# A change to a kernel

A Trainium2 kernel in Tile for eight cores. Each change is traced through the code before it is run; then its result is given, and at the end why.

## The inputs

From the reference program:

~~~python
D_MODEL = 2048
BATCH = 1
SEQ = 256
DEPTH = 1
PLE_DIM = 256
EPS = 1e-6
GM_CHUNK = 128
GM_GROUP_DIM = 128
GM_GROUPS = D_MODEL // 256
GM_WIDTH = GM_GROUPS * GM_GROUP_DIM
DN_HEAD_DIM = 128
DN_HEADS = D_MODEL // DN_HEAD_DIM
DN_WIDTH = DN_HEADS * DN_HEAD_DIM
DN_CONV = 4
DN_CHUNK = 64
D_FF = ((-(-(8 * D_MODEL) // 3) + 255) // 256) * 256
IN_SIZES = (2 * GM_WIDTH, 3 * DN_WIDTH, DN_WIDTH, DN_HEADS, DN_HEADS, 2 * D_MODEL)
IN_WIDTH = sum(IN_SIZES)
IN_SPLIT_POINTS = tuple(int(c) for c in np.cumsum(IN_SIZES)[:-1])
kernel_name = "hybrid_gmlp_gated_deltanet_block"
~~~

The reference program's inputs, by name, type and shape, before any split over the cores:

~~~text
x: bfloat16 [1, 256, 2048]
p: bfloat16 [1, 1, 256, 256]
norm_mix: bfloat16 [1, 2048]
w_in: bfloat16 [1, 2048, 14368]
gm_v_norm: bfloat16 [1, 1024]
gm_w_s: bfloat16 [1, 8, 128, 128]
gm_b_s: bfloat16 [1, 8, 128]
dn_conv_w: bfloat16 [1, 4, 6144]
dn_a_log: bfloat16 [1, 16]
dn_dt_bias: bfloat16 [1, 16]
dn_out_norm: bfloat16 [1, 128]
w_branch_a: bfloat16 [1, 1024, 2048]
w_branch_b: bfloat16 [1, 2048, 2048]
w_out: bfloat16 [1, 2048, 2048]
norm_ffn: bfloat16 [1, 2048]
w_gate_up: bfloat16 [1, 2048, 11264]
w_down: bfloat16 [1, 5632, 2048]
ple_norm: bfloat16 [1, 2048]
w_ple_gate: bfloat16 [1, 2048, 2048]
w_ple_proj: bfloat16 [1, 256, 2048]
norm_final: bfloat16 [2048]
~~~

## The kernel

This version passes the check below. Parts that the changes do not touch are left out, as marked.

~~~python
import numpy as np
import ml_dtypes
from concourse import mybir
import concourse.bass as bass
F16 = mybir.dt.float16
F32 = mybir.dt.float32
BF = mybir.dt.bfloat16
ACT = mybir.ActivationFunctionType
ALU = mybir.AluOpType
EPS = 1e-6
ALL = ("core_a", "core_b", "hbm")
GROUPS = [list(range(8))]
DFF = 5632
FC = DFF // 8
def input_shard_spec():
    return {
        "gm_v_norm": (None, ALL),
        "gm_w_s": (None, ALL, None, None),
        "gm_b_s": (None, ALL, None),
        "dn_a_log": (None, ALL),
        "dn_dt_bias": (None, ALL),
        "w_branch_a": (None, None, ALL),
# ... lines 23 to 44 left out
def kernel(tc, ins, outs):
    nc = tc.nc
    out = outs[0]
    pid = nc.partition_id()
    vpid = pid
    V, S, G, T = nc.vector, nc.scalar, nc.gpsimd, nc.tensor
# ... lines 51 to 55 left out
    with es:
        P = es.enter_context(tc.sbuf_pool(name="main", bufs=1))
        W2 = es.enter_context(tc.sbuf_pool(name="work2", bufs=2))
        MM = es.enter_context(tc.psum_pool(name="mm", bufs=2))
        DN = es.enter_context(tc.psum_pool(name="dn", bufs=5))
        TP = es.enter_context(tc.psum_pool(name="tp", bufs=1))
        WR = es.enter_context(tc.sbuf_pool(name="ring", bufs=10))
# ... lines 63 to 65 left out
        PA = stage_a.__enter__()
        def ring(shape, dt, name):
            return WR.tile(shape, dt, name=name, tag="w")
        def x8(shape, dt, name):
            return X8.tile(shape, dt, name=name, tag="x")
        def y4(shape, dt, name):
            return Y4.tile(shape, dt, name=name, tag="y")
        def mm_ps(name):
            return MM.tile([128, 512], F32, name=name, tag="mm")
        def dn_ps(name, shape, dt=F32):
            return DN.tile(shape, dt, name=name, tag="dn")
        def tp_ps(name, shape, dt=F16):
            return TP.tile(shape, dt, name=name, tag="tp")
        w_in = ins["w_in"][0].rearrange("(k p) n -> p k n", p=128)
        x_d = ins["x"][0].rearrange("(t p) d -> p t d", p=128)
        x_sb = x8([128, 2, 2048], BF, "x_sb")
        for t in range(2):
            for c in range(2):
                nc.sync.dma_start(out=x_sb[:, t, c * 1024 : c * 1024 + 1024], in_=x_d[:, t, c * 1024 : c * 1024 + 1024])
        nm = lambda a, r: a.rearrange("(r f) -> r f", f=128)
        prma = PA.tile([16, 128], BF, name="prma")
        nc.sync.dma_start(out=prma[:], in_=nm(ins["norm_mix"][0], 16))
        prmb = PA.tile([30, 128], BF, name="prmb")
        bulk = []
        def load(dst, src, throttle=False):
            ins_ = nc.sync.dma_start(out=dst, in_=src)
            if throttle:
                tc.add_manual_dep(
                    ins_.ins, bulk[-3].ins.name,
                    mybir.DependencyInfo(mybir.DependencyClass.Sync, mybir.DependencyReason.DATA),
                    reason="bulk loads in flight",
                )
            bulk.append(ins_)
        def wcols(name, base, n, split=2):
            t = ring([128, 16, n], BF, name)
            step = 16 // split
            for k in range(0, 16, step):
                load(t[:, k : k + step, :], w_in[:, k : k + step, bass.ds(pid * n + base, n)])
            return t
        def small(dst, src):
            nc.sync.dma_start(out=dst, in_=src)
        wba = PA.tile([128, 16, 32], BF, name="wba")
        load(wba[:], w_in[:, :, 10240:10272])
        wk = wcols("wk", 4096, 256, 4)
        cw = ins["dn_conv_w"][0].rearrange("j (s f) -> (j s) f", s=3)
        small(prmb[0:12, :], cw[:, bass.ds(pid * 256, 128)])
        small(prmb[12:24, :], cw[:, bass.ds(pid * 256 + 128, 128)])
        alog = PA.tile([128, 2], BF, name="alog")
        dtb = PA.tile([128, 2], BF, name="dtb")
        small(alog[:], ins["dn_a_log"][0:1, :].to_broadcast([128, 2]))
        small(dtb[:], ins["dn_dt_bias"][0:1, :].to_broadcast([128, 2]))
        small(prmb[24:26, :], nm(ins["norm_ffn"][0], 2))
        small(prmb[26:28, :], nm(ins["ple_norm"][0], 2))
        small(prmb[28:29, :], nm(ins["gm_v_norm"][0], 1))
        small(prmb[29:30, :], nm(ins["dn_out_norm"][0], 1))
        c32 = P.tile([128, 384], F32, name="c32")
        load(c32[:], c32_d[:])
        c16 = P.tile([128, 8 * 128], F16, name="c16")
        load(c16[:], c16_d[:])
        wq = wcols("wq", 2048, 256)
        wv = wcols("wv", 6144, 256)
        wz = wcols("wz", 8192, 256)
        wgm = ring([128, 16, 256], BF, "wgm")
        for base, o in ((1024, 0), (0, 128)):
            for k in (0, 8):
                load(wgm[:, k : k + 8, o : o + 128], w_in[:, k : k + 8, bass.ds(pid * 128 + base, 128)])
        ws_sb = PA.tile([128, 128], BF, name="ws_sb")
        small(ws_sb[:], ins["gm_w_s"][0, 0])
        bs_bc = PA.tile([128, 128], BF, name="bs_bc")
        small(bs_bc[:], ins["gm_b_s"][0].to_broadcast([128, 128]))
        wga = wcols("wga", 10272, 256)
        wgb = wcols("wgb", 12320, 256)
        wba_a = ring([128, 8, 256], BF, "w_bra")
        load(wba_a[:], ins["w_branch_a"][0].rearrange("(k p) n -> p k n", p=128))
        wba_b = ring([128, 16, 256], BF, "w_brb")
        wb_v = ins["w_branch_b"][0].rearrange("(k p) n -> p k n", p=128)
        for k in (0, 8):
            load(wba_b[:, k : k + 8, :], wb_v[:, k : k + 8, :])
        wout = ring([128, 16, 256], BF, "w_out")
        wo_v = ins["w_out"][0].rearrange("(k p) n -> p k n", p=128)
        for k in (0, 8):
            load(wout[:, k : k + 8, :], wo_v[:, k : k + 8, :])
        wgu_v = ins["w_gate_up"][0].rearrange("(k p) n -> p k n", p=128)
        wgu = []
        FCH = [(0, 256), (256, 256), (512, 192)]
        wgu = {}
        for f0, fn, kn in ((0, 256, 8), (256, 448, 4)):
# ... lines 153 to 167 left out
            if f0 == 0:
                x_own = P.tile([128, 2, 256], BF, name="x_own")
                load(x_own[:], x_d[:, :, bass.ds(pid * 256, 256)])
                pT_in = P.tile([128, 2, 256], BF, name="p_sb")
                load(pT_in[:], ins["p"][0, 0].rearrange("(t p) d -> p t d", p=128))
                wpp = P.tile([128, 2, 256], BF, name="w_pp")
                load(wpp[:], ins["w_ple_proj"][0].rearrange("(k p) n -> p k n", p=128))
                gfin = P.tile([128, 256], BF, name="gfin")
# ... lines 176 to 181 left out
        m_lvl = [c16[:, 256 + 128 * l : 384 + 128 * l] for l in range(6)]
        warm = tp_ps("warm", [128, 512], F32)
        wsrc = P.tile([128, 512], BF, name="wsrc")
        V.memset(wsrc[:], 1.0)
        for _ in range(14):
            T.matmul(warm[:], lhsT=wsrc[:, 0:128], rhs=wsrc[:], start=True, stop=True)
        from concourse.masks import make_identity
        idb = P.tile([128, 128], BF, name="idb")
        make_identity(nc, idb[:])
        idh = P.tile([128, 128], F16, name="idh")
        V.tensor_copy(idh[:], idb[:])
        onesb = P.tile([128, 128], BF, name="onesb")
        V.memset(onesb[:], 1.0)
        mhalf = P.tile([128, 16], F32, name="mhalf")
        V.memset(mhalf[:], -0.5)
        ones32 = P.tile([128, 16], F32, name="ones32")
        V.memset(ones32[:], 1.0)
        tl0 = P.tile([128, 1], F32, name="tl0")
        S.activation(tl0[:], mhalf[:, 0:1], ACT.Softplus)
        def bc(ap, n):
            return ap.to_broadcast([128, n])
        def rstd(ss, n, d, name, scale=1.0):
            t = W2.tile([128, n], F32, name="rs_t", tag=f"rs_t{n}")
            q = 1.0 / (scale * scale)
            V.tensor_scalar(out=t[:], in0=ss, scalar1=q / d, scalar2=q * EPS, op0=ALU.mult, op1=ALU.add)
            r = P.tile([128, n], F32, name=name)
            G.tensor_tensor(out=r[:], in0=t[:], in1=mhalf[:, :n], op=ALU.pow)
            return r
        vn = PA.tile([128, 2, 4, 128], F16, name="vn")
        V.memset(vn[:], 0.0)
        qdz = PA.tile([128, 2, 2, 2, 128], F16, name="qdz")
        V.memset(qdz[:], 0.0)
        g_mix = P.tile([128, 16], F32, name="g_mix")
        ppa = tp_ps("ppa", [128, 16], BF)
        T.transpose(ppa[:], prma[:], idb[0:16, 0:16])
        V.tensor_copy(g_mix[:], ppa[:])
        xs = x8([128, 2, 2048], F16, "xs")
        hT = x8([128, 16, 256], F16, "hT")
        xsj = xs[:].bitcast(BF)
        def after(inst, other, reason="activation table groups"):
            tc.add_manual_dep(
                inst.ins, other.ins.name,
                mybir.DependencyInfo(mybir.DependencyClass.NoSync, mybir.DependencyReason.DATA),
                reason=reason,
            )
        scaled, last_t = [], []
        for t in range(2):
            ss = W2.tile([128, 3], F32, name="xss", tag="xss")
            S.activation(xsj[:, t, :1024], x_sb[:, t, :1024], ACT.Square, accum_out=ss[:, 0:1])
            if t == 0:
                S.activation(xsj[:, t, 1024:1536], x_sb[:, t, 1024:1536], ACT.Square, accum_out=ss[:, 1:2])
                V.scalar_tensor_tensor(
                    out=xsj[:, t, 1536:], in0=x_sb[:, t, 1536:], scalar=1.0, in1=x_sb[:, t, 1536:],
                    op0=ALU.mult, op1=ALU.mult, accum_out=ss[:, 2:3],
                )
            else:
                S.activation(xsj[:, t, 1024:], x_sb[:, t, 1024:], ACT.Square, accum_out=ss[:, 1:2])
            st = W2.tile([128, 1], F32, name="xst", tag="xst")
            V.tensor_reduce(out=st[:], in_=ss[:, : 3 - t], axis=mybir.AxisListType.X, op=ALU.add)
            r = rstd(st[:], 1, 2048, f"xr{t}")
            scaled.append(V.tensor_scalar(out=xs[:, t, :], in0=x_sb[:, t, :], scalar1=r[:, 0:1], scalar2=None, op0=ALU.mult))
        for t in range(2):
            for kk in range(0, 16, 8):
                ps = dn_ps("xT", [128, 8, 128], F16)
                for k in range(8):
                    lt_ = T.transpose(ps[:, k, :], xs[:, t, (kk + k) * 128 : (kk + k + 1) * 128], idh[:])
                ev = V.tensor_tensor(
                    out=hT[:, kk : kk + 5, t * 128 : (t + 1) * 128], in0=ps[:, 0:5, :],
                    in1=g_mix[:, kk : kk + 5].unsqueeze(2).to_broadcast([128, 5, 128]), op=ALU.mult,
                )
                if t == 0 and kk == 8:
                    after(ev, scaled[1], "both halves scaled first")
                for k in range(5, 8):
                    S.activation(
                        hT[:, kk + k, t * 128 : (t + 1) * 128], ps[:, k, :], ACT.Copy,
                        scale=g_mix[:, kk + k : kk + k + 1],
                    )
            if t == 0:
                for _ in range(3):
                    after(T.matmul(warm[:], lhsT=wsrc[:, 0:128], rhs=wsrc[:], start=True, stop=True), lt_, "between transposes")
        def proj_fm(w, c0, n=256):
            ps = mm_ps("pfm")
            for k in range(16):
                T.matmul(ps[:, :n], lhsT=w[:, k, c0 : c0 + 128], rhs=hT[:, k, :], start=(k == 0), stop=(k == 15))
            return ps
        run = {}
        def open_run(dsts, n):
            run["with"] = tc.collective(replica_groups=GROUPS, shared_outs=dsts, sems=n)
            run["cc"] = run["with"].__enter__()
            run["sems"] = list(run["cc"].sems)
        def close_run():
            run["with"].__exit__(None, None, None)
        def allgather(dst, src, pattern, **how):
            sem = run["sems"].pop(0)
            inc = run["cc"].remote_dma_broadcast_einops(dst, src, remote_sem=sem, **(how or {"repeat": pattern}))
            run["cc"].wait_inc(sem, inc, acquire=[dst])
        def alltoall(dst, src, pattern):
            allgather(dst, src, None, rearrange=pattern)
        ya_all = y4([128, 8, 256], F16, "ya_all")
        yb_all = [y4([128, 8, 2, 128], F16, f"yb_all{t}") for t in range(2)]
        vss_all = P.tile([128, 8, 2], F32, name="vss_all")
        mT_all_ = x8([128, 2, 8, 2, 128], F16, "mT_all")
        mT_all = [mT_all_[:, t] for t in range(2)]
        x1_all_ = x8([128, 2, 2, 8, 128], F16, "x1_all")
        x1_all = [[x1_all_[:, t, m] for m in range(2)] for t in range(2)]
        x1s_all = [P.tile([128, 8, 1], F32, name=f"x1s_all{t}") for t in range(2)]
# ... lines 288 to 291 left out
        prmT = P.tile([128, 30], F32, name="prmT")
        ppb = tp_ps("ppb", [128, 30], BF)
        T.transpose(ppb[:], prmb[:], idb[0:30, 0:30])
        V.tensor_copy(prmT[:], ppb[:])
        g_gmv = prmT[:, 28:29]
        g_dno = P.tile([128, 1], F32, name="g_dno")
        V.tensor_scalar(out=g_dno[:], in0=prmT[:, 29:30], scalar1=0.5, scalar2=None, op0=ALU.mult)
        diag = PA.tile([128, 24, 128], BF, name="diag")
        pre = PA.tile([128, 6, 260], F16, name="pre")
        V.memset(pre[:, :, 0:3], 0.0)
        act6 = PA.tile([128, 6, 256], F16, name="act6")
        sq = PA.tile([128, 4, 256], BF, name="sq")
        def conv_diag(sidx):
            for h in range(2):
                for j in range(4):
                    q = h * 12 + j * 3 + sidx
                    (G if sidx == 2 else V).tensor_scalar(
                        out=diag[:, q, :], in0=idb[:], scalar1=prmT[:, q : q + 1], scalar2=None, op0=ALU.mult
                    )
        def conv_in(sidx, h, w):
            ti = sidx * 2 + h
            ps = proj_fm(w, h * 128)
            if sidx == 1:
                V.tensor_copy(pre[:, ti, 3:259], ps[:, :256])
            else:
                S.copy(pre[:, ti, 3:259], ps[:, :256])
        def conv(sidx, h):
            ti = sidx * 2 + h
            pc = mm_ps("pconv")[:, :256]
            for j in range(4):
                T.matmul(
                    pc, lhsT=diag[:, h * 12 + j * 3 + sidx, :], rhs=pre[:, ti, j : j + 256],
                    start=(j == 0), stop=(j == 3),
                )
            th = W2.tile([128, 256], F32, name="cth", tag="cth")
            after(S.activation(th[:], pc, ACT.Tanh, scale=0.5), first_sp)
            V.scalar_tensor_tensor(out=act6[:, ti, :], in0=th[:], scalar=1.0, in1=pc, op0=ALU.add, op1=ALU.mult)
            if sidx < 2:
                V.tensor_tensor(out=sq[:, ti, :], in0=act6[:, ti, :], in1=act6[:, ti, :], op=ALU.mult)
        pba = dn_ps("pba", [128, 2, 32])
        for t in range(2):
            for k in range(16):
                T.matmul(
                    pba[:, t, :], lhsT=hT[:, k, t * 128 : (t + 1) * 128], rhs=wba[:, k, :],
                    start=(k == 0), stop=(k == 15),
                )
        sm = lambda name: PA.tile([128, 2, 2], F32, name=name)
        zz, bb, gg = sm("zz"), sm("bb"), sm("gg")
        V.tensor_tensor(
            out=zz[:], in0=pba[:, :, bass.ds(vpid * 2 + 16, 2)], in1=dtb[:].unsqueeze(1).to_broadcast([128, 2, 2]), op=ALU.add
        )
        first_sp = S.activation(zz[:], zz[:], ACT.Softplus)
        V.tensor_copy(bb[:], pba[:, :, bass.ds(vpid * 2, 2)])
        ea = PA.tile([128, 2], F32, name="ea")
        after(S.activation(ea[:], alog[:], ACT.Exp), first_sp)
        V.scalar_tensor_tensor(
            out=gg[:], in0=zz[:], scalar=-1.0, in1=ea[:].unsqueeze(1).to_broadcast([128, 2, 2]),
# ... lines 349 to 360 left out
        gcs = PA.tile([128, 8], F32, name="gcs")
        V.tensor_copy(gcs[:], pg[:])
        decm = PA.tile([128, 4, 128], F32, name="decm")
# ... lines 364 to 369 left out
        G.tensor_tensor(out=decm[:], in0=decm[:], in1=m_strict.unsqueeze(1).to_broadcast([128, 4, 128]), op=ALU.mult)
        dec = PA.tile([128, 4, 128], F32, name="dec")
# ... lines 372 to 378 left out
        beta = PA.tile([128, 4], F32, name="beta")
        V.tensor_scalar(out=beta[:], in0=tb[:].rearrange("p t h -> p (t h)"), scalar1=1.0, scalar2=0.5, op0=ALU.add, op1=ALU.mult)
        bhalf = PA.tile([128, 4], F32, name="bhalf")
        V.tensor_scalar(out=bhalf[:], in0=beta[:], scalar1=0.5, scalar2=None, op0=ALU.mult)
        def l2(s):
            pn = dn_ps("pn", [128, 2, 2])
            for t in range(2):
                for h in range(2):
                    T.matmul(pn[:, t, h : h + 1], lhsT=sq[:, 2 * s + h, t * 128 : (t + 1) * 128], rhs=onesb[:, 0:1], start=True, stop=True)
            nt = PA.tile([128, 4], F32, name=f"nt{s}")
            scale = 128.0 if s == 0 else 1.0
            V.tensor_scalar(out=nt[:], in0=pn[:].rearrange("p t h -> p (t h)"), scalar1=4.0 * EPS, scalar2=scale, op0=ALU.add, op1=ALU.mult)
            return nt
        conv(1, 0)
        conv(1, 1)
        kbg = PA.tile([128, 4, 128], F16, name="kbg")
        ktl = PA.tile([128, 4, 128], F16, name="ktl")
        vb = PA.tile([128, 4, 128], F16, name="vb")
        M = PA.tile([128, 4, 128], F16, name="M")
        Y = PA.tile([128, 4, 128], F16, name="Y")
        Ml = [PA.tile([128, 4, 128], F16, name=f"Ml{l}") for l in range(5)]
        qkT = PA.tile([128, 4, 128], F16, name="qkT")
        X = [PA.tile([128, 4, 128], F16, name=f"X{i}") for i in range(2)]
        Xt = [PA.tile([128, 4, 128], F16, name=f"Xt{i}") for i in range(2)]
        W1 = PA.tile([128, 4, 128], F16, name="W1")
        nwT = PA.tile([128, 4, 128], F16, name="nwT")
        Sst = [PA.tile([128, 2, 128], F16, name=f"Sst{i}") for i in range(2)]
        on = PA.tile([128, 4, 128], F16, name="on")
        yb = [P.tile([128, 2, 128], F16, name=f"yb{t}") for t in range(2)]
        nk = l2(1)
        rc = PA.tile([128, 4], F32, name="rc")
        V.reciprocal(rc[:], nk[:])
        bn = PA.tile([128, 4], F32, name="bn")
# ... lines 412 to 419 left out
        for t in range(2):
            a2 = slice(2 * t, 2 * t + 2)
            mb = lambda m: m.unsqueeze(1).to_broadcast([128, 2, 128])
            for h in range(2):
# ... lines 424 to 426 left out
                )
            V.tensor_tensor(out=Y[:, a2, :], in0=M[:, a2, :], in1=mb(m_lvl[0]), op=ALU.mult)
            ptm = dn_ps("ptm", [128, 2, 128])
            for h in range(2):
                T.matmul(ptm[:, h, :], lhsT=idh[:], rhs=idh[:], start=True, stop=False)
                T.matmul(ptm[:, h, :], lhsT=Y[:, 2 * t + h, :], rhs=idh[:], start=False, stop=True)
            S.copy(Xt[0][:, a2, :], ptm[:])
            V.tensor_tensor(out=Ml[0][:, a2, :], in0=M[:, a2, :], in1=mb(m_lvl[1]), op=ALU.mult)
            V.tensor_tensor(out=X[0][:, a2, :], in0=Y[:, a2, :], in1=mb(idh[:]), op=ALU.add)
        for l in range(1, 5):
            e = V if l < 2 else G
            e.tensor_tensor(out=Ml[l][:], in0=M[:], in1=m_lvl[l + 1].unsqueeze(1).to_broadcast([128, 4, 128]), op=ALU.mult)
        def inv_level(l):
            xc, xtc, xn, xtn = X[l % 2], Xt[l % 2], X[1 - l % 2], Xt[1 - l % 2]
            for t in range(2):
                a2 = slice(2 * t, 2 * t + 2)
                pw = dn_ps("pw", [128, 2, 128])
                for h in range(2):
                    a = 2 * t + h
                    T.matmul(pw[:, h, :], lhsT=Ml[l][:, a, :], rhs=xtc[:, a, :], start=True, stop=True)
                    S.copy(W1[:, a, :], pw[:, h, :])
                px = dn_ps("px", [128, 2, 2, 128])
                for h in range(2):
                    a = 2 * t + h
                    T.matmul(px[:, 0, h, :], lhsT=xc[:, a, :], rhs=W1[:, a, :], start=True, stop=True)
                    V.tensor_tensor(out=xtn[:, a, :], in0=px[:, 0, h, :], in1=xtc[:, a, :], op=ALU.add)
                if l < 4:
                    for h in range(2):
                        a = 2 * t + h
                        T.matmul(px[:, 1, h, :], lhsT=idh[:], rhs=xc[:, a, :], start=True, stop=False)
                        T.matmul(px[:, 1, h, :], lhsT=W1[:, a, :], rhs=xc[:, a, :], start=False, stop=True)
                    S.copy(xn[:, a2, :], px[:, 1])
        conv_diag(0)
        conv_diag(2)
        for l in range(5):
# ... lines 462 to 475 left out
        S.activation(dec[:], dec[:], ACT.Exp)
        G.tensor_tensor(out=dec[:], in0=dec[:], in1=m_incl.unsqueeze(1).to_broadcast([128, 4, 128]), op=ALU.mult)
        egc = PA.tile([128, 4], F32, name="egc")
        S.activation(egc[:], gcs[:, 0:4], ACT.Exp)
        etl = PA.tile([128, 4], F32, name="etl")
        V.tensor_sub(etl[:], gcs[:, 4:8], gcs[:, 0:4])
        S.activation(etl[:], etl[:], ACT.Exp)
        egrow = PA.tile([128, 4, 128], F32, name="egrow")
        last_exp = S.activation(egrow[:], growp[:], ACT.Exp)
        kgs = PA.tile([128, 4], F32, name="kgs")
        V.scalar_tensor_tensor(out=kgs[:], in0=egc[:], scalar=-1.0, in1=bn[:], op0=ALU.mult, op1=ALU.mult)
        vbs = PA.tile([128, 4], F32, name="vbs")
        G.tensor_tensor(out=vbs[:], in0=nk[:], in1=mhalf[:, :4], op=ALU.pow)
        V.tensor_mul(vbs[:], vbs[:], bhalf[:])
        nq = l2(0)
        nqe = PA.tile([128, 4], F32, name="nqe")
        V.tensor_scalar(out=nqe[:], in0=nq[:], scalar1=EPS, scalar2=None, op0=ALU.mult)
# ... lines 493 to 499 left out
        zs = PA.tile([128, 2, 256], F16, name="zs")
# ... lines 501 to 521 left out
        def chain(inst, key):
            if key in chains:
                after(inst, chains[key], "accumulation group order")
            chains[key] = inst
        def closed(inst, key):
            tc.add_manual_dep(
                inst.ins, chains[key].ins.name,
                mybir.DependencyInfo(mybir.DependencyClass.Sync, mybir.DependencyReason.DATA),
                reason="accumulation group closed",
            )
        pvs, pos, oss_, ptos = {}, {}, {}, {}
        first = lambda n: n == 0
        def scan_u(n):
            t = n // 2
            pvs[n] = dn_ps("pv", [128, 2, 128])
            for h in range(2):
                a = 2 * t + h
                chain(T.matmul(pvs[n][:, h, :], lhsT=Ti[a], rhs=vb[:, a, :], start=h == 0, stop=first(n) and h == 1), ("pv", n))
        def scan_v(n):
            t, c = n // 2, n % 2
            r = slice(c * 64, c * 64 + 64)
            for h in range(2):
                if not first(n):
                    chain(T.matmul(pvs[n][:, h, :], lhsT=nwT[:, 2 * t + h, :], rhs=Sst[n % 2][:, h, :], start=False, stop=h == 1), ("pv", n))
            closed(S.copy(vn[r, c, 2 * t : 2 * t + 2, :], pvs[n][r, :, :]), ("pv", n))
        egi = PA.tile([128, 2, 2, 128], F16, name="egi")
# ... lines 548 to 552 left out
        def scan_e(n):
            psns[n] = dn_ps("psn", [128, 2, 128])
            for h in range(2):
                chain(T.matmul(psns[n][:, h, :], lhsT=egi[:, n - 1, h, :], rhs=Sst[n % 2][:, h, :], start=h == 0, stop=False), ("psn", n))
        def scan_s(n):
            t, c = n // 2, n % 2
            if first(n):
                psns[n] = dn_ps("psn", [128, 2, 128])
            for h in range(2):
                a = 2 * t + h
                chain(
                    T.matmul(psns[n][:, h, :], lhsT=ktl[:, a, :], rhs=vn[:, c, a, :], start=first(n) and h == 0, stop=h == 1),
                    ("psn", n),
                )
            closed(V.tensor_copy(Sst[1 - n % 2][:], psns[n][:]), ("psn", n))
        def scan_o(n):
            t, c = n // 2, n % 2
            if c == 0:
                pos[t] = dn_ps("po", [128, 2, 128])
            for h in range(2):
                a = 2 * t + h
                chain(T.matmul(pos[t][:, h, :], lhsT=qkT[:, a, :], rhs=vn[:, c, a, :], start=c == 0 and h == 0, stop=False), ("po", t))
                if not first(n):
                    chain(
                        T.matmul(pos[t][:, h, :], lhsT=qdz[:, h, t, c, :], rhs=Sst[n % 2][:, h, :], start=False, stop=c == 1 and h == 1),
                        ("po", t),
                    )
        def out_stats(t):
            oss = W2.tile([128, 2], F32, name="oss", tag="oss")
            jk = W2.tile([128, 2, 128], BF, name="ojunk", tag="ojunk")
            for h in range(2):
                closed(S.activation(jk[:, h, :], pos[t][:, h, :], ACT.Square, accum_out=oss[:, h : h + 1]), ("po", t))
            V.scalar_tensor_tensor(out=oss[:], in0=oss[:], scalar=1.0 / 128, in1=nqe[:, 2 * t : 2 * t + 2], op0=ALU.mult, op1=ALU.add)
            oss_[t] = P.tile([128, 2], F32, name=f"ro{t}")
            G.tensor_tensor(out=oss_[t][:], in0=oss[:], in1=mhalf[:, :2], op=ALU.pow)
        def out_norm(t):
            ro = oss_[t]
            S.activation(on[:, 2 * t, :], pos[t][:, 0, :], ACT.Copy, scale=ro[:, 0:1])
            V.tensor_scalar(out=on[:, 2 * t + 1, :], in0=pos[t][:, 1, :], scalar1=ro[:, 1:2], scalar2=None, op0=ALU.mult)
        def out_send(t):
            sl = slice(t * 128, (t + 1) * 128)
            pto = tp_ps("pto", [128, 2, 128])
            for h in range(2):
                T.transpose(pto[:, h, :], on[:, 2 * t + h, :], idh[:])
            V.scalar_tensor_tensor(
                out=yb[t][:], in0=pto[:], scalar=g_dno[:, 0:1], in1=zs[:, :, sl], op0=ALU.mult, op1=ALU.mult
            )
            allgather(yb_all[t][:], yb[t][:], "R p h f -> S p R h f")
        gv = PA.tile([128, 2, 128], F32, name="gv")
        vss = P.tile([128, 2], F32, name="vss")
        for t in range(2):
# ... lines 604 to 608 left out
            jk = W2.tile([128, 128], BF, name="gjunk", tag="gjunk")
            S.activation(jk[:], gv[:, t, :], ACT.Square, accum_out=vss[:, t : t + 1])
        allgather(vss_all[:], vss[:], "R p f -> S p R f")
        uT = PA.tile([128, 256], F32, name="uT")
        ps = proj_fm(wgm, 128)
        last_gelu = S.activation(uT[:], ps[:, :256], ACT.Gelu)
        after(last_gelu, gi_)
        wst = PA.tile([128, 128], BF, name="wst")
        psw = tp_ps("psw", [128, 128], BF)
        T.transpose(psw[:], ws_sb[:], idb[:])
        causal = PA.tile([128, 128], BF, name="causal")
        V.memset(causal[:], 1.0)
        G.affine_select(out=causal[:], in_=causal[:], pattern=[[1, 128]], compare_op=ALU.is_ge, fill=0.0, base=0, channel_multiplier=-1)
        V.tensor_tensor(out=wst[:], in0=psw[:], in1=causal[:], op=ALU.mult)
        rvs = {}
        def gate_stats():
            vst = P.tile([128, 2], F32, name="vst")
            V.tensor_reduce(out=vst[:], in_=vss_all[:].rearrange("p r t -> p t r"), axis=mybir.AxisListType.X, op=ALU.add)
            rvs[0] = rstd(vst[:], 2, 1024, "rv")
        def gate_norm():
            rvs[1] = PA.tile([128, 2, 128], F16, name="vnorm")
            for t in range(2):
                V.tensor_scalar(out=rvs[1][:, t, :], in0=gv[:, t, :], scalar1=rvs[0][:, t : t + 1], scalar2=None, op0=ALU.mult)
        def gate_mix():
            psv = dn_ps("psv", [128, 2, 128])
            for t in range(2):
                T.matmul(psv[:, t, :], lhsT=rvs[1][:, t, :], rhs=wst[:], start=True, stop=True)
            ya = P.tile([128, 256], F16, name="ya")
            yat = PA.tile([128, 2, 128], F32, name="yat")
            V.scalar_tensor_tensor(
                out=yat[:], in0=psv[:], scalar=g_gmv, in1=bs_bc[:].unsqueeze(1).to_broadcast([128, 2, 128]),
                op0=ALU.mult, op1=ALU.add,
            )
            V.tensor_tensor(out=ya[:], in0=yat[:].rearrange("p t i -> p (t i)"), in1=uT[:], op=ALU.mult)
            allgather(ya_all[:], ya[:], "R p f -> S p R f")
# ... lines 644 to 646 left out
            def step(k):
                if k == 0:
                    box["ps"] = mm_ps("pfill")
                T.matmul(
                    box["ps"][:, :128], lhsT=w[:, k, c0 : c0 + 128], rhs=hT[:, k, t * 128 : (t + 1) * 128],
                    start=(k == 0), stop=(k == 15),
                )
                if k == 15:
                    evac(box["ps"])
            for k in range(16):
                fillers.append((step, k))
        def fill(n):
            for _ in range(min(n, len(fillers))):
                f, k = fillers.pop(0)
                f(k)
        def z_evac(h, t):
            def evac(ps):
                th = W2.tile([128, 128], F32, name="zth", tag="zth")
                S.activation(th[:], ps[:, :128], ACT.Tanh, scale=0.5)
                V.scalar_tensor_tensor(
                    out=zs[:, h, t * 128 : (t + 1) * 128], in0=th[:], scalar=1.0, in1=ps[:, :128], op0=ALU.add, op1=ALU.mult
                )
            return evac
        gates = P.tile([128, 4, 256], F32, name="gates")
        def gate_evac(gi, t):
            return lambda ps: S.activation(gates[:, gi, t * 128 : (t + 1) * 128], ps[:, :128], ACT.Tanh, scale=0.5)
# ... lines 673 to 678 left out
        ET = mybir.EngineType
# ... lines 680 to 716 left out
        xT = P.tile([128, 2, 256], BF, name="xT_own")
        xgT = P.tile([128, 2, 256], F32, name="xgT")
        gsc = P.tile([128, 4], F32, name="gsc")
        gh = P.tile([128, 2], F32, name="gh")
        def x_prep():
            px = tp_ps("pxo", [128, 2, 256], BF)
            for m in range(2):
                for t in range(2):
                    T.transpose(px[:, m, t * 128 : (t + 1) * 128], x_own[:, t, m * 128 : (m + 1) * 128], idb[:])
            V.tensor_copy(xT[:], px[:])
            V.tensor_tensor(out=xgT[:], in0=px[:], in1=gsc[:, 0:2].unsqueeze(2).to_broadcast([128, 2, 256]), op=ALU.mult)
        pT = P.tile([128, 2, 256], BF, name="pT")
        pph = P.tile([128, 2, 256], F16, name="pph")
        def p_tr():
            pst = dn_ps("pst", [128, 2, 256], BF)
            for t in range(2):
                for k in range(2):
                    T.transpose(pst[:, k, t * 128 : (t + 1) * 128], pT_in[:, t, k * 128 : (k + 1) * 128], idb[:])
            V.tensor_copy(pT[:], pst[:])
        def p_proj():
            ps = mm_ps("pph_ps")
            for t in range(2):
                for k in range(2):
                    T.matmul(ps[:, t * 256 : (t + 1) * 256], lhsT=pT[:, k, t * 128 : (t + 1) * 128], rhs=wpp[:, k, :], start=(k == 0), stop=(k == 1))
            S.mul(pph[:].rearrange("p t f -> p (t f)"), ps[:], 0.5)
            S.mul(gfs[:], gfin[:], 1.0 / 64.0)
        gfs = P.tile([128, 256], F16, name="gfs")
        V.tensor_scalar(out=gsc[:], in0=prmT[:, 24:28], scalar1=1.0 / 16.0, scalar2=None, op0=ALU.mult)
        V.tensor_scalar(out=gh[:], in0=prmT[:, 24:26], scalar1=1.0 / 32.0, scalar2=None, op0=ALU.mult)
        stage_a.__exit__(None, None, None)
        PB = es.enter_context(tc.sbuf_pool(name="stageB", bufs=1, reuse_waits="tile"))
        PW = [(0, 128), (128, 128)]
        mT = [P.tile([128, 2, 128], F16, name=f"mT{t}") for t in range(2)]
        x1T = PB.tile([128, 2, 2, 128], F32, name="x1T")
        x1g = PB.tile([128, 2, 2, 128], F32, name="x1g")
        wd = [ring([128, 2, 2048], BF, f"w_d{q}") for q in range(3)]
        wpg = ring([128, 16, 256], BF, "w_pg")
        def late_loads(inst):
            def late(dst, src):
                tc.add_manual_dep(
                    nc.sync.dma_start(out=dst, in_=src).ins, inst.ins.name,
                    mybir.DependencyInfo(mybir.DependencyClass.Sync, mybir.DependencyReason.DATA),
                    reason="exchanges first",
                )
# ... lines 761 to 767 left out
        x1h = PB.tile([128, 2, 2, 128], F16, name="x1h")
        x1p = PB.tile([128, 2, 2, 128], F16, name="x1p")
        x2p = PB.tile([128, 2, 2, 128], F16, name="x2p")
        x1s = P.tile([128, 2], F32, name="x1s")
        x2s = P.tile([128, 2], F32, name="x2s")
        x2_all_ = x8([128, 2, 2, 8, 128], F16, "x2_all")
        x2_all = [[x2_all_[:, t, m] for m in range(2)] for t in range(2)]
        x2s_all = [P.tile([128, 8, 1], F32, name=f"x2s_all{t}") for t in range(2)]
        x3p = [P.tile([128, 130], F32, name=f"x3p{t}") for t in range(2)]
        x3_all = [PB.tile([128, 8, 130], F32, name=f"x3_all{t}") for t in range(2)]
        rsp = [[PB.tile([128, 8, PW[c][1]], F16, name=f"rsp{t}{c}") for c in range(2)] for t in range(2)]
        rs_all = [[PB.tile([128, 8, 128], F16, name=f"rs_all{t}{m}") for m in range(2)] for t in range(2)]
        x2h = PB.tile([128, 2, 256], F16, name="x2h")
        fT = PB.tile([128, 2, 6, 128], F16, name="fT")
        ma = P.tile([128, 2, 2, 128], F32, name="ma")
# ... lines 783 to 796 left out
        def branch_mm(t, m):
            if m == 0:
                pbs[t] = mm_ps("pb")
            for k in range(16):
                T.matmul(
                    pbs[t][:, m * 128 : (m + 1) * 128], lhsT=wba_b[:, k, m * 128 : (m + 1) * 128],
                    rhs=yb_all[t][:, k // 2, k % 2, :], start=(k == 0), stop=(k == 15),
                )
        def branch_send(t):
            sl = slice(t * 128, (t + 1) * 128)
            tmp = W2.tile([128, 2, 128], F32, name="mtmp", tag="mtmp")
            V.scalar_tensor_tensor(out=tmp[:], in0=gates[:, 2:4, sl], scalar=1.0, in1=pbs[t][:, :256].rearrange("p (m i) -> p m i", m=2), op0=ALU.add, op1=ALU.mult)
            last_ = V.tensor_tensor(out=mT[t][:], in0=tmp[:], in1=ma[:, t], op=ALU.add)
            allgather(mT_all[t], mT[t][:], "R p h f -> S p R h f")
            return last_
        xhs = {}
        def square_sum(src, acc, q):
            jk = W2.tile([128, 256], BF, name="njunk", tag="njunk")
            S.activation(jk[:, : src.shape[-1]], src, ACT.Square, scale=(q / 2048.0) ** 0.5, accum_out=acc)
        def recv_rstd(sums, name, q):
            n = sums.shape[2]
            ss = W2.tile([128, 1], F32, name="rss", tag="rss")
            jk = W2.tile([128, 8, n], F32, name="sjunk", tag=f"sjunk{n}")
            V.scalar_tensor_tensor(
                out=jk[:], in0=sums, scalar=q * EPS / (8 * n), in1=ones32[:, : 8 * n].rearrange("p (r n) -> p r n", r=8),
                op0=ALU.add, op1=ALU.mult, accum_out=ss[:],
            )
            r = P.tile([128, 1], F32, name=name)
            G.tensor_tensor(out=r[:], in0=ss[:], in1=mhalf[:, 0:1], op=ALU.pow)
            return r
        QF, QP, QZ = 1.0 / 256, 1.0 / 64, 1.0 / 4096
        def attn_out(t):
# ... lines 829 to 841 left out
            xhs[t] = x1h[:, t]
        def token_sums(t, acc, q, dst):
            pt = tp_ps("ptn", [128, 2, 128])
            for m in range(2):
                T.transpose(pt[:, m, :], xhs[t][:, m, :], idh[:])
            square_sum(pt[:].rearrange("p m f -> p (m f)"), acc, q)
            allgather(dst, acc, "R p f -> S p R f")
            return pt
# ... lines 850 to 863 left out
        def up_act(t, ci):
            ps, fn, r = ups[t, ci], FCH[ci][1], rf[t]
            sg = W2.tile([128, 256], F32, name="sg", tag="sg")
            S.activation(sg[:, :fn], ps[:, :fn], ACT.Silu, scale=r[:, 0:1])
            ft = W2.tile([128, 256], F16, name="ft", tag="ft")
            V.scalar_tensor_tensor(
                out=ft[:, :fn], in0=ps[:, fn : 2 * fn], scalar=r[:, 0:1], in1=sg[:, :fn], op0=ALU.mult, op1=ALU.mult
            )
            fts[t, ci] = ft
# ... lines 873 to 885 left out
        DG = [(0, 0, 4), (0, 4, 4), (1, 0, 4), (1, 4, 4)]
# ... lines 887 to 901 left out
        def ffn_down(t):
            down_mm(t, 0, [0, 1, 2, 3])
            down_mm(t, 1, [0, 1, 2, 3])
            up_tr(t, 2)
            down_mm(t, 2, [0, 1])
            down_mm(t, 0, [4, 5])
            down_mm(t, 1, [4, 5])
            down_mm(t, 2, [2, 3, 4, 5])
            down_mm(t, 3, [0, 1, 2, 3, 4, 5])
        def residual2(t, m):
            ps = dn_ps("prs", [128, 128])
            for r in range(8):
                T.matmul(ps[:], lhsT=rs_all[t][m][:, r, :], rhs=idh[:], start=(r == 0), stop=(r == 7))
            V.scalar_tensor_tensor(out=x2p[:, t, m, :], in0=ps[:], scalar=gsc[:, 2 + m : 3 + m], in1=x1g[:, t, m, :], op0=ALU.mult, op1=ALU.add)
            allgather(x2_all[t][m], x2p[:, t, m, :], "R p f -> S p R f")
            if t == 0:
                if m == 0:
                    xhs[t] = W2.tile([128, 2, 128], F16, name="xh", tag="xh")
                V.tensor_tensor(out=xhs[t][:, m, :], in0=ps[:], in1=x1T[:, t, m, :], op=ALU.add)
        ptoks = {}
        def residual2_tok(t, m):
            if m == 0:
                ptoks[t] = [dn_ps("ptok", [128, 2, 128]), None]
            ps = ptoks[t][0]
            for r in range(8):
                T.matmul(ps[:, m, :], lhsT=idh[:], rhs=rs_all[t][m][:, r, :], start=(r == 0), stop=False)
            T.matmul(ps[:, m, :], lhsT=x1h[:, t, m, :], rhs=idh[:], start=False, stop=True)
        def residual2_sums(t):
            if t in ptoks:
                pt = ptoks[t][0]
                square_sum(pt[:].rearrange("p m f -> p (m f)"), x2s[:, t : t + 1], QP)
                allgather(x2s_all[t][:], x2s[:, t : t + 1], "R p f -> S p R f")
            else:
                pt = token_sums(t, x2s[:, t : t + 1], QP, x2s_all[t][:])
            V.tensor_tensor(out=x2h[:, t, :], in0=pt[:].rearrange("p m f -> p (m f)"), in1=pph[:, t, :], op=ALU.add)
        pples = {}
        def ple_mm(t, m, n):
            if m == 0:
                pples[t, n] = dn_ps("pple", [128, 128])
            for r in range(8):
                T.matmul(
                    pples[t, n][:], lhsT=x2_all[t][m][:, r, :], rhs=wpg[:, 2 * r + m, n * 128 : (n + 1) * 128],
                    start=(m == 0 and r == 0), stop=(m == 1 and r == 7),
                )
        rps = {}
        def ple_rstd(t):
            rps[t] = recv_rstd(x2s_all[t][:], f"rp{t}", QP)
        def ple(t, n):
            sl = slice(n * 128, (n + 1) * 128)
            th = W2.tile([128, 128], F16, name="th", tag="th")
            S.activation(th[:], pples[t, n][:], ACT.Tanh, scale=rps[t][:, 0:1])
            x3 = W2.tile([128, 128], F16, name="x3", tag="x3")
            V.tensor_tensor(out=x3[:], in0=th[:], in1=pph[:, t, sl], op=ALU.mult)
            V.tensor_tensor(out=x3[:], in0=x3[:], in1=x2h[:, t, sl], op=ALU.add)
            square_sum(x3[:], x3p[t][:, 128 + n : 129 + n], QZ)
            V.tensor_tensor(out=x3p[t][:, n * 64 : n * 64 + 64].bitcast(F16), in0=x3[:], in1=gfs[:, sl], op=ALU.mult)
            a, b = (0, 64) if n == 0 else (64, 130)
            allgather(x3_all[t][:, :, a:b], x3p[t][:, a:b], "R p f -> S p R f")
        def finish(t):
            r = recv_rstd(x3_all[t][:, :, 128:130], f"rz{t}", QZ)
            ob = y4([128, 8, 256], BF, f"ob{t}")
            ov = out[0, t * 128 : (t + 1) * 128, :].rearrange("p (r f) -> p r f", r=8)
            src = lambda a, b: x3_all[t][:, a:b, 0:128].bitcast(F16)
            V.tensor_scalar(out=ob[:, 0:2, :], in0=src(0, 2), scalar1=r[:, 0:1], scalar2=None, op0=ALU.mult)
            S.activation(ob[:, 5:8, :], src(5, 8), ACT.Copy, scale=r[:, 0:1])
            V.tensor_scalar(out=ob[:, 2:5, :], in0=src(2, 5), scalar1=r[:, 0:1], scalar2=None, op0=ALU.mult)
            for a, b in ((0, 2), (2, 5), (5, 8)):
                (S if a == 5 else nc.sync).dma_start(out=ov[:, a:b, :], in_=ob[:, a:b, :])
        def keep_warm(n):
            ps = dn_ps("keep", [128, 512])
            for _ in range(n):
                T.matmul(ps[:], lhsT=wsrc[:, 0:128], rhs=wsrc[:], start=True, stop=True)
# ... lines 974 to 986 left out
        tl = W2.tile([128, 1], F32, name="silu_load", tag="xst")
# ... lines 988 to 1044 left out
~~~

## The check

Each version is built for the chip and then run in the instruction-level simulator with its race detector on. The run must end, and the outputs must be finite and agree with the reference within bounds. A version can fail by a data race, a semaphore race, a deadlock, NaN or inf, wrong values, a read of memory that it has not written, or a refusal by the build. The simulator fills memory that was never written with NaN and refuses most reads of bytes that still belong to an earlier tile. Tile gives a tile its slot at its first write; tiles of one tag take their slots in the order in which the code first writes them, while other ready work may be reordered; a deadlock over slots is found when the kernel is built. The race detector takes semaphore waits and drains, with what follows from them, as order. Queue order serves between TensorE's matmuls and transposes, except in the row-tile case below; on another engine it does not order a compute instruction's write after an earlier compute instruction's read, whatever the distance. It also counts as data races, when nothing orders them, two engines on one PSUM bank and 32-partition quadrant, reads included; two matmuls from different row tiles of one tiling mode into one bank and quadrant; and two Pool instructions in which different Q7 cores both read or both write the same 16 partitions, the cores being counted from each operand's start partition. A wait on an engine's compute instruction covers its earlier compute instructions. Most reads of SBUF or PSUM bytes last written under another tensor's name are refused, padding included.

## Change 1, to the kernel above

~~~diff
--- before.py
+++ after.py
@@ -84,8 +84,9 @@
                 nc.sync.dma_start(out=x_sb[:, t, c * 1024 : c * 1024 + 1024], in_=x_d[:, t, c * 1024 : c * 1024 + 1024])
         nm = lambda a, r: a.rearrange("(r f) -> r f", f=128)
         prma = PA.tile([16, 128], BF, name="prma")
-        nc.sync.dma_start(out=prma[:], in_=nm(ins["norm_mix"][0], 16))
-        prmb = PA.tile([30, 128], BF, name="prmb")
+        S.dma_start(out=prma[:], in_=nm(ins["norm_mix"][0], 16))
+        prmc = PA.tile([24, 128], BF, name="prmc")
+        prmb = PA.tile([6, 128], BF, name="prmb")
         bulk = []
         def load(dst, src, throttle=False):
             ins_ = nc.sync.dma_start(out=dst, in_=src)
@@ -104,26 +105,26 @@
             return t
         def small(dst, src):
             nc.sync.dma_start(out=dst, in_=src)
+        cw = ins["dn_conv_w"][0].rearrange("j (s f) -> (j s) f", s=3)
+        for h in range(2):
+            S.dma_start(out=prmc[h * 12 : h * 12 + 12, :], in_=cw[:, bass.ds(nc.scalar.partition_id() * 256 + h * 128, 128)])
+        alog = PA.tile([128, 2], BF, name="alog")
+        dtb = PA.tile([128, 2], BF, name="dtb")
+        S.dma_start(out=dtb[:], in_=ins["dn_dt_bias"][0:1, :].to_broadcast([128, 2]))
+        wk = wcols("wk", 4096, 256, 4)
         wba = PA.tile([128, 16, 32], BF, name="wba")
         load(wba[:], w_in[:, :, 10240:10272])
-        wk = wcols("wk", 4096, 256, 4)
-        cw = ins["dn_conv_w"][0].rearrange("j (s f) -> (j s) f", s=3)
-        small(prmb[0:12, :], cw[:, bass.ds(pid * 256, 128)])
-        small(prmb[12:24, :], cw[:, bass.ds(pid * 256 + 128, 128)])
-        alog = PA.tile([128, 2], BF, name="alog")
-        dtb = PA.tile([128, 2], BF, name="dtb")
-        small(alog[:], ins["dn_a_log"][0:1, :].to_broadcast([128, 2]))
-        small(dtb[:], ins["dn_dt_bias"][0:1, :].to_broadcast([128, 2]))
-        small(prmb[24:26, :], nm(ins["norm_ffn"][0], 2))
-        small(prmb[26:28, :], nm(ins["ple_norm"][0], 2))
-        small(prmb[28:29, :], nm(ins["gm_v_norm"][0], 1))
-        small(prmb[29:30, :], nm(ins["dn_out_norm"][0], 1))
         c32 = P.tile([128, 384], F32, name="c32")
         load(c32[:], c32_d[:])
         c16 = P.tile([128, 8 * 128], F16, name="c16")
         load(c16[:], c16_d[:])
         wq = wcols("wq", 2048, 256)
         wv = wcols("wv", 6144, 256)
+        small(alog[:], ins["dn_a_log"][0:1, :].to_broadcast([128, 2]))
+        small(prmb[0:2, :], nm(ins["norm_ffn"][0], 2))
+        small(prmb[2:4, :], nm(ins["ple_norm"][0], 2))
+        small(prmb[4:5, :], nm(ins["gm_v_norm"][0], 1))
+        small(prmb[5:6, :], nm(ins["dn_out_norm"][0], 1))
         wz = wcols("wz", 8192, 256)
         wgm = ring([128, 16, 256], BF, "wgm")
         for base, o in ((1024, 0), (0, 128)):
@@ -196,6 +197,8 @@
         V.memset(mhalf[:], -0.5)
         ones32 = P.tile([128, 16], F32, name="ones32")
         V.memset(ones32[:], 1.0)
+        r2048 = P.tile([128, 4], F32, name="r2048")
+        V.memset(r2048[:], 1.0 / 2048)
         tl0 = P.tile([128, 1], F32, name="tl0")
         S.activation(tl0[:], mhalf[:, 0:1], ACT.Softplus)
         def bc(ap, n):
@@ -212,53 +215,53 @@
         qdz = PA.tile([128, 2, 2, 2, 128], F16, name="qdz")
         V.memset(qdz[:], 0.0)
         g_mix = P.tile([128, 16], F32, name="g_mix")
-        ppa = tp_ps("ppa", [128, 16], BF)
+        ppa = dn_ps("ppa", [128, 16], BF)
         T.transpose(ppa[:], prma[:], idb[0:16, 0:16])
         V.tensor_copy(g_mix[:], ppa[:])
-        xs = x8([128, 2, 2048], F16, "xs")
+        xj = PA.tile([128, 1024], BF, name="xj")
         hT = x8([128, 16, 256], F16, "hT")
-        xsj = xs[:].bitcast(BF)
         def after(inst, other, reason="activation table groups"):
             tc.add_manual_dep(
                 inst.ins, other.ins.name,
                 mybir.DependencyInfo(mybir.DependencyClass.NoSync, mybir.DependencyReason.DATA),
                 reason=reason,
             )
-        scaled, last_t = [], []
+        dg = [PA.tile([128, 128], F16, name=f"dg{t}") for t in range(2)]
+        def sq_act(t, a, b, acc):
+            return S.activation(xj[:, 0 : b - a], x_sb[:, t, a:b], ACT.Square, accum_out=acc)
+        def sq_dve(t, a, b, acc):
+            return V.scalar_tensor_tensor(
+                out=xj[:, 512 : 512 + b - a], in0=x_sb[:, t, a:b], scalar=1.0, in1=x_sb[:, t, a:b],
+                op0=ALU.mult, op1=ALU.mult, accum_out=acc,
+            )
+        xss = [W2.tile([128, 4], F32, name="xss", tag="xss") for t in range(2)]
         for t in range(2):
-            ss = W2.tile([128, 3], F32, name="xss", tag="xss")
-            S.activation(xsj[:, t, :1024], x_sb[:, t, :1024], ACT.Square, accum_out=ss[:, 0:1])
-            if t == 0:
-                S.activation(xsj[:, t, 1024:1536], x_sb[:, t, 1024:1536], ACT.Square, accum_out=ss[:, 1:2])
-                V.scalar_tensor_tensor(
-                    out=xsj[:, t, 1536:], in0=x_sb[:, t, 1536:], scalar=1.0, in1=x_sb[:, t, 1536:],
-                    op0=ALU.mult, op1=ALU.mult, accum_out=ss[:, 2:3],
-                )
-            else:
-                S.activation(xsj[:, t, 1024:], x_sb[:, t, 1024:], ACT.Square, accum_out=ss[:, 1:2])
+            for c in range(2):
+                sq_act(t, c * 1024, c * 1024 + 512, xss[t][:, 2 * c : 2 * c + 1])
+                last_sq = sq_dve(t, c * 1024 + 512, c * 1024 + 1024, xss[t][:, 2 * c + 1 : 2 * c + 2])
             st = W2.tile([128, 1], F32, name="xst", tag="xst")
-            V.tensor_reduce(out=st[:], in_=ss[:, : 3 - t], axis=mybir.AxisListType.X, op=ALU.add)
-            r = rstd(st[:], 1, 2048, f"xr{t}")
-            scaled.append(V.tensor_scalar(out=xs[:, t, :], in0=x_sb[:, t, :], scalar1=r[:, 0:1], scalar2=None, op0=ALU.mult))
+            xjk = W2.tile([128, 4], F32, name="xjk", tag="xjk")
+            V.scalar_tensor_tensor(
+                out=xjk[:], in0=xss[t][:], scalar=EPS * 512, in1=r2048[:, 0:4], op0=ALU.add, op1=ALU.mult, accum_out=st[:],
+            )
+            r = P.tile([128, 1], F32, name=f"xr{t}")
+            G.tensor_tensor(out=r[:], in0=st[:], in1=mhalf[:, :1], op=ALU.pow)
+            V.tensor_scalar(out=dg[t][:], in0=idh[:], scalar1=r[:, 0:1], scalar2=None, op0=ALU.mult)
         for t in range(2):
-            for kk in range(0, 16, 8):
-                ps = dn_ps("xT", [128, 8, 128], F16)
-                for k in range(8):
-                    lt_ = T.transpose(ps[:, k, :], xs[:, t, (kk + k) * 128 : (kk + k + 1) * 128], idh[:])
-                ev = V.tensor_tensor(
-                    out=hT[:, kk : kk + 5, t * 128 : (t + 1) * 128], in0=ps[:, 0:5, :],
-                    in1=g_mix[:, kk : kk + 5].unsqueeze(2).to_broadcast([128, 5, 128]), op=ALU.mult,
-                )
-                if t == 0 and kk == 8:
-                    after(ev, scaled[1], "both halves scaled first")
-                for k in range(5, 8):
-                    S.activation(
-                        hT[:, kk + k, t * 128 : (t + 1) * 128], ps[:, k, :], ACT.Copy,
-                        scale=g_mix[:, kk + k : kk + k + 1],
+            for q in range(4):
+                ps = dn_ps("xT", [128, 4, 128])
+                for k in range(4):
+                    kk = q * 4 + k
+                    T.matmul(ps[:, k, :], lhsT=x_sb[:, t, kk * 128 : kk * 128 + 128], rhs=dg[t][:], start=True, stop=True)
+                if q == 1 or (t == 1 and q == 3):
+                    for k in range(4):
+                        kk = q * 4 + k
+                        S.activation(hT[:, kk, t * 128 : (t + 1) * 128], ps[:, k, :], ACT.Copy, scale=g_mix[:, kk : kk + 1])
+                else:
+                    V.tensor_tensor(
+                        out=hT[:, q * 4 : q * 4 + 4, t * 128 : (t + 1) * 128], in0=ps[:],
+                        in1=g_mix[:, q * 4 : q * 4 + 4].unsqueeze(2).to_broadcast([128, 4, 128]), op=ALU.mult,
                     )
-            if t == 0:
-                for _ in range(3):
-                    after(T.matmul(warm[:], lhsT=wsrc[:, 0:128], rhs=wsrc[:], start=True, stop=True), lt_, "between transposes")
         def proj_fm(w, c0, n=256):
             ps = mm_ps("pfm")
             for k in range(16):
@@ -289,10 +292,14 @@
             [vss_all[:], yb_all[0][:], ya_all[:], yb_all[1][:], *mT_all, *x1_all[0], *x1_all[1]]
             + [a[:] for a in x1s_all], 12,
         )
+        cwT = P.tile([128, 24], F32, name="cwT")
+        ppc = tp_ps("ppc", [128, 24], BF)
+        T.transpose(ppc[:], prmc[:], idb[0:24, 0:24])
+        V.tensor_copy(cwT[:], ppc[:])
         prmT = P.tile([128, 30], F32, name="prmT")
-        ppb = tp_ps("ppb", [128, 30], BF)
-        T.transpose(ppb[:], prmb[:], idb[0:30, 0:30])
-        V.tensor_copy(prmT[:], ppb[:])
+        ppb = tp_ps("ppb", [128, 6], BF)
+        T.transpose(ppb[:], prmb[:], idb[0:6, 0:6])
+        V.tensor_copy(prmT[:, 24:30], ppb[:])
         g_gmv = prmT[:, 28:29]
         g_dno = P.tile([128, 1], F32, name="g_dno")
         V.tensor_scalar(out=g_dno[:], in0=prmT[:, 29:30], scalar1=0.5, scalar2=None, op0=ALU.mult)
@@ -305,9 +312,7 @@
             for h in range(2):
                 for j in range(4):
                     q = h * 12 + j * 3 + sidx
-                    (G if sidx == 2 else V).tensor_scalar(
-                        out=diag[:, q, :], in0=idb[:], scalar1=prmT[:, q : q + 1], scalar2=None, op0=ALU.mult
-                    )
+                    V.tensor_scalar(out=diag[:, q, :], in0=idb[:], scalar1=cwT[:, q : q + 1], scalar2=None, op0=ALU.mult)
         def conv_in(sidx, h, w):
             ti = sidx * 2 + h
             ps = proj_fm(w, h * 128)
@@ -317,12 +322,23 @@
                 S.copy(pre[:, ti, 3:259], ps[:, :256])
         def conv(sidx, h):
             ti = sidx * 2 + h
-            pc = mm_ps("pconv")[:, :256]
-            for j in range(4):
-                T.matmul(
-                    pc, lhsT=diag[:, h * 12 + j * 3 + sidx, :], rhs=pre[:, ti, j : j + 256],
-                    start=(j == 0), stop=(j == 3),
-                )
+            if sidx < 2:
+                pc = mm_ps("pconv")[:, :256]
+                for j in range(4):
+                    T.matmul(
+                        pc, lhsT=diag[:, h * 12 + j * 3 + sidx, :], rhs=pre[:, ti, j : j + 256],
+                        start=(j == 0), stop=(j == 3),
+                    )
+            else:
+                pc = PA.tile([128, 256], F32, name=f"vconv{h}")[:]
+                for j in range(4):
+                    q = h * 12 + j * 3 + sidx
+                    if j == 0:
+                        G.tensor_scalar(out=pc, in0=pre[:, ti, j : j + 256], scalar1=cwT[:, q : q + 1], scalar2=None, op0=ALU.mult)
+                    else:
+                        G.scalar_tensor_tensor(
+                            out=pc, in0=pre[:, ti, j : j + 256], scalar=cwT[:, q : q + 1], in1=pc, op0=ALU.mult, op1=ALU.add
+                        )
             th = W2.tile([128, 256], F32, name="cth", tag="cth")
             after(S.activation(th[:], pc, ACT.Tanh, scale=0.5), first_sp)
             V.scalar_tensor_tensor(out=act6[:, ti, :], in0=th[:], scalar=1.0, in1=pc, op0=ALU.add, op1=ALU.mult)
@@ -445,19 +461,18 @@
                     a = 2 * t + h
                     T.matmul(pw[:, h, :], lhsT=Ml[l][:, a, :], rhs=xtc[:, a, :], start=True, stop=True)
                     S.copy(W1[:, a, :], pw[:, h, :])
-                px = dn_ps("px", [128, 2, 2, 128])
+                px = dn_ps("px", [128, 2, 128])
                 for h in range(2):
                     a = 2 * t + h
-                    T.matmul(px[:, 0, h, :], lhsT=xc[:, a, :], rhs=W1[:, a, :], start=True, stop=True)
-                    V.tensor_tensor(out=xtn[:, a, :], in0=px[:, 0, h, :], in1=xtc[:, a, :], op=ALU.add)
+                    T.matmul(px[:, h, :], lhsT=xc[:, a, :], rhs=W1[:, a, :], start=True, stop=True)
+                    V.tensor_tensor(out=xtn[:, a, :], in0=px[:, h, :], in1=xtc[:, a, :], op=ALU.add)
                 if l < 4:
+                    px1 = dn_ps("px1", [128, 2, 128])
                     for h in range(2):
                         a = 2 * t + h
-                        T.matmul(px[:, 1, h, :], lhsT=idh[:], rhs=xc[:, a, :], start=True, stop=False)
-                        T.matmul(px[:, 1, h, :], lhsT=W1[:, a, :], rhs=xc[:, a, :], start=False, stop=True)
-                    S.copy(xn[:, a2, :], px[:, 1])
+                        T.matmul(px1[:, h, :], lhsT=W1[:, a, :], rhs=xc[:, a, :], start=True, stop=True)
+                    V.tensor_tensor(out=xn[:, a2, :], in0=px1[:], in1=xc[:, a2, :], op=ALU.add)
         conv_diag(0)
-        conv_diag(2)
         for l in range(5):
             inv_level(l)
             if l == 0:
~~~

### Trace

1. The hunks in order.
 - `prma` loads from the ACT queue. `prmb` [30,128] splits into `prmc` [24,128] and `prmb` [6,128].
 - `prmc` and `dtb` load from the ACT queue, and `wba`, `alog` and `prmb` load later.
 - New `r2048` [128,4] F32.
 - `ppa` moves from tag "tp" to "dn".
 - `xs` leaves tag "x". `xj`, `dg0/1`, `xss` [128,4] and `xjk` arrive. Transposes become matmuls against diagonals, and the late `warm` matmuls go.
 - New `cwT` [128,24]. `prmT` is written only in columns 24:30.
 - `conv_diag` uses V and `cwT`. `conv(2,h)` runs on Pool in `vconv0/1`.
 - `px` splits into `px` and `px1`, the identity matmul becomes a V add, and `conv_diag(2)` goes.

2. Parameter loads. Does each row of `prmc` get the old contents? For h=0, rows 0:12 take columns pid*256. For h=1, rows 12:24 take pid*256+128. These are the removed lines' offsets, and all 24 rows are written. `prmb` rows 0:2, 2:4, 4:5 and 5:6 fill six rows. `T.transpose(ppb[:], prmb[:], idb[0:6, 0:6])` gives [128,6], copied to `prmT[:, 24:30]`. The old indices hold: `norm_ffn` 24:26, `ple_norm` 26:28, `gm_v_norm` 28, `dn_out_norm` 29. Both BF transposes have even counts (24 and 6) at unit step, so the PSUM pairing rule for 2-byte transposes leaves every element in place.

3. Are `prmT` columns 0:24, now unwritten, read anywhere printed? `g_gmv` reads 28, `g_dno` 29, `gsc` 24:28, `gh` 24:26. Both conv paths read `cwT`, written in full by `V.tensor_copy(cwT[:], ppc[:])`. No printed reader remains.

4. Row statistics. For t=0, c=0, ACT squares columns 0:512 into `xj[:, 0:512]` and V squares 512:1024 into `xj[:, 512:1024]`. For c=1 the sources are 1024:1536 and 1536:2048. Accumulators 0, 1, 2 and 3 are all written before `in0=xss[t][:]`. The t=1 trip uses the second "xss" tile, and W2 has two slots. The engines use disjoint halves of `xj`, and repeated writes are tracked tile accesses. The sum is (Σ + 4·EPS·512)/2048 = Σ/2048 + EPS, the same quantity as before. `r2048[:, 0:4]` is filled by its memset. The pow on Pool reads SBUF only.

5. Scaled transposes. `lhsT=x_sb[:, t, kk*128:...]` is tokens × features and `rhs=dg[t]` is diag(r), so out[feature, token] = x·r. The operands are BF with F16, both 2-byte; `proj_fm` already pairs BF weights with F16 `hT`. Rounding r to F16 costs about 2^-11 relative, of the order of the former F16 rounding of `xs`. `ps` [128,4,128] F32 is 2048 bytes, one bank. Do the four `start=True` matmuls destroy each other? The flag clears bits and not data, and nothing accumulates there.

6. Coverage of `hT`. For t=0, q=1 goes to ACT and q=0,2,3 to V. For t=1, q=1 and 3 go to ACT. Each q covers four k, giving k 0..15 in both token halves. Each bank has one evacuating engine after its matmuls. Eight "xT" tiles pass through five dn slots, each released by its own evacuation, so no wait closes on itself. `ppa` is released by the `g_mix` copy.

7. Tag "tp" has one buffer: `warm`, then `ppc`, then `ppb`. `warm` has no later matmul in the printed code, so it releases. `ppc` releases at the `cwT` copy, before `ppb`'s first write.

8. Tag "x" without `xs`: the order is `x_sb`, `hT`, `mT_all`, `x1_all`, `x2_all`. The buffer count is in an unprinted line. Could a shared output now land on live `hT`? With three slots `mT_all` takes the unused one, `x1_all` takes `x_sb`'s and `x2_all` takes `hT`'s, as before for `x2_all`. With four, `x1_all` is fresh and `x2_all` takes `x_sb`'s. `x_sb` is last read by the scaled-transpose matmuls, which need no exchange. With two, `x1_all` follows `hT` both before and after. No new cycle appears.

9. Pool convolution. `pc` is [128,256] F32 in SBUF. j=0 writes all of it, and j=1,2,3 do pre·w + pc in place. The source windows are 0:256 to 3:259, and `pre` has 0:3 from the memset and 3:259 from `conv_in`. Scalar indices for h=0 are 2,5,8,11 and for h=1 are 14,17,20,23, all below 24. All operands start at partition 0, so each Q7 core keeps its own 16 partitions. No operand is in PSUM. `G.scalar_tensor_tensor` is new on this engine, and the Trainium skill does not say whether Pool accepts it. The V instruction reading `th` and `pc` has two SBUF inputs starting in the same quadrant. `diag` for sidx 2 is neither written nor read.

10. Inverse levels. The old sum was I·xc + W1ᵀ·xc. The new one is PSUM W1ᵀ·xc plus SBUF `xc[:, a2, :]`, cast to F16: the same value with one PSUM input. h=0 and h=1 fill both halves of `px1` before the V add. `px` is written by h=0, read by V, then written by h=1. It is one tile, so those same-bank accesses are serialized, and h=1's start keeps h=0's data. The third dn tile per trip (`pw`, `px`, `px1`) is released by its own reader, so five slots suffice.

11. Space. New bytes per partition: `xj` 2048, `dg` 512, `vconv` 2048, `prmc` 256, and about 200 of small tiles, near 5 KiB. The ring is 81920. Visible stage A tiles come to about 52.9 KB before the change, main about 25.3 KB, work2 about 13.4 KB. With three slots each for X8 and Y4 (36864) the old sum is about 210336, against about 212992 usable in the Trainium skill's SBUF size accounting. The growth would then pass the limit. With two X8 slots it fits. The counts and several tiles are unprinted, so the total cannot be formed. This stays an open risk of refusal.

12. Engine-specific index. `nc.scalar.partition_id() * 256 + h * 128` is evaluated for the ACT queue that issues the DMA, so index and issuer agree.

13. Weighing. Values, coverage, banks and slot order all close. The riskiest new access is the in-place `pc` chain on Pool, closed by the full write at j=0 and matching start partitions. Two build questions remain: space first, then the Pool opcode. Neither is certain from the printed lines. The forecast is a pass, with refusal by the build as the main alternative.

Verdict before the run: it passes the check (chance of passing: 62 in 100).

### Result

The version was refused by the build.

~~~text
ValueError: I-794: Engine Pool is invalid for TensorScalarPtr instruction. Must be DVE. A scalar_tensor_tensor runs only on the Vector engine (DVE), and the compiler refuses the program. Use nc.vector.scalar_tensor_tensor
~~~

## Trying a fix

Step 9 left open whether Pool takes `G.scalar_tensor_tensor`, and the build refuses it: I-794, TensorScalarPtr must be DVE. Only taps 1 to 3 use it. Issuing them on V keeps the convolution off TensorE and needs no product tile; `G.tensor_scalar` stays, as removed `conv_diag` lines used it.

~~~diff
--- before.py
+++ after.py
@@ -337,5 +337,5 @@
                         G.tensor_scalar(out=pc, in0=pre[:, ti, j : j + 256], scalar1=cwT[:, q : q + 1], scalar2=None, op0=ALU.mult)
                     else:
-                        G.scalar_tensor_tensor(
+                        V.scalar_tensor_tensor(
                             out=pc, in0=pre[:, ti, j : j + 256], scalar=cwT[:, q : q + 1], in1=pc, op0=ALU.mult, op1=ALU.add
                         )
~~~

Taps 1 to 3 then run on an engine that the message names as legal. `pc` passes from the Pool write at j=0 to three in-place V updates over exactly the same bytes, which Tile orders as accesses to one tile. Both SBUF tensor inputs start at partition 0. No tile or byte is added. What remains is the space total of step 11, or a second fault in left-out callers that this refusal hid; a pass is likelier. Chance of passing: 76 in 100.

The patched version was refused by the build.

~~~text
ValueError: Not enough space for pool "stageA" with 56.40625 kb per partition, max_allocated=0 in MemoryType.SB. There was 53.75 kb per partition left
Pool allocated at kernel.py:66
~~~

### A second try, on top of the first

The I-794 refusal is gone, and the space fault it hid now shows, the risk of step 11. Pool "stageA" asks for 56.40625 KiB per partition where 53.75 are left: 2.65625 KiB, or 2720 bytes, too many. The change put `xj` (1024 BF, 2048 bytes) and `vconv0`, `vconv1` (256 F32, 1024 each) into `PA`, with `dg` and `prmc` beside them, while `xs`, which it removed, lay in another pool. The repair has to save 2720 bytes; this one saves them inside `PA`. `xj` takes squares that nothing reads, before any `conv` writes `sq`, whose 4 times 256 BF are also 2048 bytes, so one tile can serve both. Each `conv(2, h)` finishes with its `pc` itself, so both can share one slot. That frees 3072 bytes and shrinks no live data.

~~~diff
--- before.py
+++ after.py
@@ -219,5 +219,6 @@
         T.transpose(ppa[:], prma[:], idb[0:16, 0:16])
         V.tensor_copy(g_mix[:], ppa[:])
-        xj = PA.tile([128, 1024], BF, name="xj")
+        sq = PA.tile([128, 4, 256], BF, name="sq")
+        xj = sq[:].rearrange("p a f -> p (a f)")
         hT = x8([128, 16, 256], F16, "hT")
         def after(inst, other, reason="activation table groups"):
@@ -308,5 +309,4 @@
         V.memset(pre[:, :, 0:3], 0.0)
         act6 = PA.tile([128, 6, 256], F16, name="act6")
-        sq = PA.tile([128, 4, 256], BF, name="sq")
         def conv_diag(sidx):
             for h in range(2):
@@ -331,5 +331,5 @@
                     )
             else:
-                pc = PA.tile([128, 256], F32, name=f"vconv{h}")[:]
+                pc = PA.tile([128, 256], F32, name=f"vconv{h}", tag="vconv")[:]
                 for j in range(4):
                     q = h * 12 + j * 3 + sidx
~~~

The pool falls to 53.40625 KiB, 352 bytes under what is left, provided it has one buffer per tag. `conv` overwrites `sq` before `l2` reads it, and Tile orders those writes after the squares. The second `vconv` waits only for the first one's tanh and V update, which need nothing later, so no slot cycle forms. The larger `main` and `work2` pools also leave less room for stage B, whose total is not printed; that is the main risk left. Chance of passing: 77 in 100.

The patched version passed the check.

The pass confirms that the program now builds and that its order and values hold in the simulator; the patched version was not run on a chip. The patch cures both faults. It gives up most of the Pool convolution: only the first product stays there. It also lets the second `vconv` wait for the first one's slot. No run tested the `sq` sharing or the shared tag alone. The callers of `conv(2, h)` and the buffer count of `PA` are in left-out lines, so for them the argument rests on the pass. The second try also called `work2` larger, which the printed lines do not show: `work2` gains tag "xjk", but the only printed use of tag "rs_t1" is gone. `main` does grow, by `r2048` and `cwT`. No other printed place needs mending.

## Why change 1 failed

Two build rules decide the case. The first comes from the message: a scalar_tensor_tensor runs only on the Vector engine. Before the change the `sidx == 2` convolution was four matmuls on TensorE, and each printed scalar_tensor_tensor was issued on `V`.

The second is about space: a pool must fit in the bytes per partition that the pools opened earlier leave. The second message shows it for "stageA". Taking `xs` out of tag "x" did not offset the new tiles: tag "x" still holds `x_sb` and `hT` at the same tile size, and its slots belong to `X8`, not to `PA`. `main`, larger by `r2048` and `cwT`, also leaves "stageA" less room. Before the change the convolution's results lay in PSUM and the squares' unread output lay in `xs`, so neither took room in `PA`. The first refusal came before this one could show.

On a chip. The build refuses this version, so no program exists and nothing reaches a chip.

The trace in hindsight. Step 9 reached the line and called `G.scalar_tensor_tensor` new on this engine, then left the question open. Step 13 ranked it behind space and forecast a pass. It named the in-place `pc` chain as the riskiest access but closed only its bytes and partitions, not the opcode's legality. The printed kernel gave a warning: Pool issues `tensor_tensor`, `tensor_scalar` and `affine_select`, while every scalar_tensor_tensor is on `V`. That pattern is evidence, not proof; the rule itself is taken from the message.

Step 11's space risk was real as well, and the run after the first try confirmed it. That step listed `xj` and `vconv` as the largest additions. It set the growth against a total that it could not form. The patched version takes back 3072 bytes in `PA`, from exactly those two. Step 8's slot orders hold for the printed tiles.

To carry over. When a change moves arithmetic to another engine, check each opcode's legality there before its values and partitions; scalar_tensor_tensor is refused on Pool and must be issued on the Vector engine. Then add up the new tiles pool by pool: a tile removed from one pool makes no room in another while its slots stay, and the first refusal can hide the second.
